# A change to a kernel

A Trainium2 kernel in raw Bass. Each change is traced through the code before it is run; then its result is given, and at the end why.

## The inputs

From the reference program:

~~~python
D_MODEL = 1024
BATCH = 1
SEQ = 256
DEPTH = 2
GRID_W = 64
CTX_LEN = 256
N_MIXERS = 4
HEAD_DIM = 64
ATTN_SCALE = HEAD_DIM ** -0.5
ROPE_THETA = 10000.0
NORM_EPS = 1e-6
Q_BLOCK = 128
N_MOD = 6
DA_HEADS = D_MODEL // (2 * HEAD_DIM)
NA_HEADS = D_MODEL // HEAD_DIM
NA_ROWS_MAX = 8
NA_COLS = 16
LRU_WIDTH = D_MODEL
LRU_BLOCK = 256
LRU_BLOCKS = LRU_WIDTH // LRU_BLOCK
LRU_CONV = 4
LRU_C = 8.0
GQA_Q_HEADS = D_MODEL // HEAD_DIM
GQA_KV_HEADS = GQA_Q_HEADS // 4
D_FF = 4 * D_MODEL
N_FOX = 6
N_DSA = 5
N_SB = 5
N_IDX_HEADS = 8
IDX_DIM = 64
TOPK_MAX = 256
N_MEM = 256
N_CA_HEADS = 4
CA_HEAD_DIM = 128
D_FF_2 = 2816
N_BRANCH = 3
HALF_STEP = 0.5
FGATE_BIAS_OFFSET = 3.0
FOX_W = N_FOX * HEAD_DIM
DSA_W = N_DSA * HEAD_DIM
SB_W = N_SB * HEAD_DIM
CA_W = N_CA_HEADS * CA_HEAD_DIM
IN_SPLITS = (3 * FOX_W, N_FOX, 3 * DSA_W, N_IDX_HEADS * IDX_DIM, IDX_DIM, N_IDX_HEADS, 3 * SB_W, N_BRANCH * D_MODEL)
_drawn_inputs = setup_inputs
def setup_inputs(seed=0):
    out = dict(first_inputs(seed))
    for name, value in second_inputs(seed + 1).items():
        if name != "x":
            out[name + "_2"] = value
    return out
def setup_inputs(seed=0):
    import zlib
    import numpy as np
    out = dict(_drawn_inputs(seed))
    spreads = {}
    factors = {'norm1_g': 6.374,
     'norm2_g': 3.005,
     'a_q_norm_g': 8.0,
     'a_k_norm_g': 8.0,
     'a_lambda_q1': 4.54,
     'a_lambda_k1': 5.833,
     'a_lambda_q2': 4.504,
     'a_lambda_k2': 5.464,
     'a_subln_g': 5.749,
     'b_q_norm_g': 8.0,
     'b_k_norm_g': 8.0,
     'b_rpb': 8.0,
     'ffn1_norm_2': 4.157,
     'mix_norm_2': 2.883,
     'b_fgate_2': 49.704,
     'ca_norm_2': 8.0,
     'mem_norm_2': 8.0,
     'ffn2_norm_2': 5.457,
     'final_norm_2': 7.895}
    for name, (base, spread) in spreads.items():
        noise = np.random.default_rng([zlib.crc32(name.encode()), seed]).standard_normal(out[name].shape)
        drawn = base * np.exp(spread * noise) if base else spread * noise
        out[name] = jnp.asarray(drawn.astype(out[name].dtype))
    for name, factor in factors.items():
        out[name] = (out[name] * factor).astype(out[name].dtype)
    return out
~~~

## The kernel

This version passes the check below. Parts that the changes do not touch are left out, as marked.

~~~python
import math
from contextlib import ExitStack
import numpy as np
import concourse.bass as bass
from concourse import mybir
F32 = mybir.dt.float32
F32R = mybir.dt.float32r
I32 = mybir.dt.int32
ALU = mybir.AluOpType
ACT = mybir.ActivationFunctionType
P = 128
D = 1024
KT = D // P
S = 256
CTX = slice(0, S)
LAT = slice(S, 2 * S)
ALL = slice(0, 2 * S)
DEPTH = 2
HEAD = 64
GRID_W = 64
FF1 = 4 * D
FF2 = 2816
N_MOD = 6
MOD_BLOCKS = N_MOD * D // 256
# ... lines 25 to 31 stand in the diff
NA_COLS, NA_ROWS_MAX = 16, 8
RPB_R, RPB_C = 2 * NA_ROWS_MAX - 1, 2 * NA_COLS - 1
N_FOX, N_DSA, N_SB, N_IDX = 6, 5, 5, 8
# ... lines 35 to 51 left out
RING = 3
SPLIT = 2
SLOT = 2048
ARENA = 225 * 1000
CHUNK = 4
BANKS = 4
MEMORY_CHUNK = 3
ROWS = {}
def _rows():
    n = 0
    for name, count in (("norm1", 16), ("norm2", 16), ("bmod", 96), ("ffn1", 16), ("mix", 16),
                        ("ca", 16), ("mem", 16), ("ffn2", 16), ("final", 8), ("aq", 1), ("ak", 1), ("bq", 1), ("bk", 1),
                        ("subln", 1)):
        ROWS[name] = n
        n += count
    return n
N_ROWS = _rows()
CONST = {}
def constant_pack():
    parts = []
    def put(name, a):
        full = np.zeros((P, a.shape[1]), np.float32)
        full[: a.shape[0]] = a
        CONST[name] = (sum(x.shape[1] for x in parts), a.shape[1])
        parts.append(full)
# ... lines 77 to 89 stand in the diff
            pb[b + i + 32, b + i] = -1.0
# ... lines 91 to 103 stand in the diff
    put("ncausal", np.where(t[None, None, :] <= tok[:, :, None], 0.0, NEG).reshape(P, 2 * S))
    qc, kc = p % GRID_W, t % GRID_W
    start = np.clip(qc - NA_COLS // 2, 0, GRID_W - NA_COLS)
# ... lines 107 to 138 stand in the diff
    def more(self, sem, n=1):
        self.count[sem.name] = self.count.get(sem.name, 0) + n
        return self.count[sem.name]
# ... lines 142 to 148 left out
NEAR_STEPS = [(pair, t) for pair in range(NA_HEADS // 2) for t in range(2)]
# ... lines 150 to 165 left out
def search_part(i):
    return divmod(i, 4) if i < 8 else None
# ... lines 168 to 176 stand in the diff
    ctx = ExitStack()
    with ctx:
        start = (nc.sbuf_base + 31) // 32 * 32
        here, where = [start], {}
        ctx.enter_context(nc.sbuf_tensor("arena", [P, ARENA // 4], F32))
        def over(name, shape, at, dt=F32):
# ... lines 183 to 190 left out
        def sem(name):
            sems[name] = ctx.enter_context(nc.semaphore(name))
            return sems[name]
        XT = place("XT", [P, KT, 2 * S])
# ... lines 195 to 198 left out
        BIG = place("BIG", [P, 14336])
# ... lines 200 to 206 left out
        con = place("con", [P, PACK.shape[1]])
        cols = place("cols", [P, N_ROWS])
        MOD = place("MOD", [P, DEPTH, N_MOD * KT, 2])
        AM = place("AM", [P, 2, KT, 2])
        gq = place("gq", [P, 6])
        lamt = place("lamt", [P, 8])
        bfg = place("bfg", [P, DEPTH, N_FOX])
        RS = place("RS", [P, 2 * S])
        RM = place("RM", [P, S])
        XQ = place("XQ", [P, 2, 2 * S])
# ... lines 217 to 222 left out
        TMP = place("TMP", [P, 2, 512])
# ... lines 224 to 238 left out
        def C(name):
            a, n = CONST[name]
            return con[:, a:a + n]
        def big(at, tiles, width):
            return BIG[:, at:at + tiles * width].rearrange("p (t n) -> p t n", n=width)
        xtok = big(0, 4, D)
        rowc = big(11264, 1, P)
        rowt = big(4096, 2, P)
# ... lines 247 to 255 stand in the diff
        bias = [(x if c < 2 else x.rearrange("p a b -> p (a b)")).rearrange("p (t h k) -> p t h k", t=2, h=4)
                for c, x in enumerate(bias)]
        FQ, FK, FV = big(0, 3, S), big(768, 3, S), big(1536, 2, FOX_W)
# ... lines 259 to 272 left out
        def bias_rows(c):
            out = []
            for t in range(2):
                for r in range(2):
                    at = 4 * c * RPB_R * RPB_C + (NA_ROWS_MAX - 1 - 2 * t - r) * RPB_C + NA_COLS - 1
# ... lines 278 to 286 left out
        O_AT = {"fox": 0, "dsa": 3, "sb": 6, "near": 0, "mem": 0}
        M_AT = (9, 10, 11, 12, 13, 14, 15, 8)
        pa = [ctx.enter_context(nc.psum_tensor(f"pa{i}", [P, 512], F32)) for i in range(BANKS)]
        pv = [ctx.enter_context(nc.psum_tensor(f"pv{i}", [P, 512], F32)) for i in range(BANKS)]
# ... lines 291 to 296 stand in the diff
        w_split = sem("w_split")
        t_ready = sem("t_ready")
        hi_ready = sem("hi_ready")
# ... lines 300 to 305 stand in the diff
        tok_in = sem("tok_in")
        mem_in = sem("mem_in")
# ... lines 308 to 311 left out
        c_ready = sem("c_ready")
# ... lines 313 to 321 left out
        lam_p = sem("lam_p")
        lam_e = sem("lam_e")
# ... lines 324 to 350 left out
        WHOLE = slice(0, P)
# ... lines 352 to 355 left out
            block_of(tiles, n, (0, tiles, 0, n, WHOLE, w[:, c0:c0 + n].rearrange("(t p) n -> p t n", p=P)), split=split)
        def by_columns(w, c0, c1, n=256, split=True):
# ... lines 358 to 364 stand in the diff
            if i == 0:
                by_columns(I["w_mod"][0], 0, FIRST_MOD * 256, 256, False)
                later = [columns_of_modulation(m) for m in range(LATER_MOD)]
# ... lines 368 to 394 left out
        def head_out(w, heads, last=slice(0, HEAD)):
# ... lines 396 to 452 left out
        done = {}
        def col(name, k, n=1):
            return cols[:, ROWS[name] + k:ROWS[name] + k + n]
# ... lines 456 to 483 left out
        for name, key in (("norm1", "norm1_g"), ("norm2", "norm2_g"), ("bmod", "b_mod"), ("ffn1", "ffn1_norm_2"),
                          ("mix", "mix_norm_2"), ("ca", "ca_norm_2"), ("mem", "mem_norm_2"), ("ffn2", "ffn2_norm_2"),
                          ("subln", "a_subln_g")):
            put_rows(name, I[key].rearrange("l (k p) -> (l k) p", p=P))
        put_rows("final", I["final_norm_2"].rearrange("(k p) -> k p", p=P))
        for name, key in (("aq", "a_q_norm_g"), ("ak", "a_k_norm_g"), ("bq", "b_q_norm_g"), ("bk", "b_k_norm_g")):
# ... lines 490 to 492 left out
        ROW_LOADS = len(row_loads)
# ... lines 494 to 496 left out
        block = ctx.enter_context(nc.Block())
        @block.tensor
        def _(pe):
            seen = Seen()
            state = {"block": 0, "raw": 0, "split": 0, "used": 0}
            def mm(o, lhsT, rhs, start, stop, full=None):
                m = nc.tensor.matmul(o, lhsT=lhsT, rhs=rhs, start=start, stop=stop)
                if full is not None:
                    m.then_inc(full, 1)
# ... lines 506 to 523 left out
            def used(pool, key, block=None):
                done[state["block"] if block is None else block] = (pool.full, pool.nth(key))
# ... lines 526 to 592 left out
            def norm(key, tcols):
                N = tcols.stop - tcols.start
                group(A, key, lambda b: b[:, 0:N],
                      [(C("ones")[:, 0:P], squares(k)[:, 0:N], lambda: pe.wait_ge(sq_ready, seen.more(sq_ready)))
                       for k in range(KT)])
            def turn_in(key, tok, tiles):
                for k in range(KT):
                    if V.taken():
                        pe.wait_ge(v_free, V.taken())
                    b = V.take((key, k))
                    for t in range(tiles):
                        turn(b[:, t * P:(t + 1) * P], tok[:, t, k * P:(k + 1) * P], v_full if t == tiles - 1 else None)
            def turn_rows(key, rows):
                if V.taken():
                    pe.wait_ge(v_free, V.taken())
# ... lines 608 to 655 stand in the diff
                        for m in range(2 if kind == "diff" else 1):
                            pairs = scores(*todo[i], m)
                            if V.taken():
                                pe.wait_ge(v_free, V.taken())
                            b = V.take((tag, "S", i, m))
                            for j, (q, k, *where) in enumerate(pairs):
                                last = j == len(pairs) - 1
# ... lines 663 to 720 left out
            def first_layer(i):
# ... lines 722 to 727 left out
                for j in range(order + 2):
                    if j < order:
                        if j % 2 == 0:
                            wh, wl = split_slot()
                            at = state["block"]
# ... lines 733 to 744 left out
                    if 0 <= j - 1 < order:
                        c = tiles[j - 1][1]
                        n = c.stop - c.start
                        pe.wait_ge(a_free, A.nth(("qk", i, j - 1)))
                        group(A, ("qs", i, j - 1), lambda b: b[:, 0:n], [(C("block"), SQ[:, (j - 1) % 2, 0:n], None)])
                    if j >= order:
                        tokens_major(A, ("v", i, j - order), split_slot(), CTX_TOKS + LAT_TOKS)
                    if j >= 2 and i == 0:
# ... lines 753 to 758 stand in the diff
                    if i == 0:
                        next_modulation(order + n)
                if i == 0:
                    pe.wait_ge(q_ready, seen.more(q_ready, order))
                    todo = units("diff")
                    pe.wait_ge(a_free, A.nth((("v", i, 3), 3)))
                    def head_sums(step_):
                        h = head_norm(step_, 8)
                        if h is not None:
                            pe.wait_ge(o_sq, seen.more(o_sq))
                            group(A, ("os", i, h), lambda b: b[:, 0:512], [(C("ones")[:, 0:P], SQ[:, h % 2, :], None)])
# ... lines 770 to 775 stand in the diff
                              lambda h, t: Va[:, t, h * P:(h + 1) * P], P, lambda h: slice(0, P), behind=head_sums)
                    N, tc = 512, ALL
                    src = ht(ALL)
# ... lines 779 to 782 left out
                else:
                    pe.wait_ge(qn_ready, seen.more(qn_ready, order))
                    pe.wait_ge(a_free, A.nth((("v", i, 3), 3)))
# ... lines 786 to 789 left out
                for n in range(4):
                    if n == 0 and i == 0:
# ... lines 792 to 797 stand in the diff
                        pe.wait_ge(mem_in, 16)
                        turn_in("m", memtok, 2)
# ... lines 800 to 810 left out
            def ffn(l, which):
# ... lines 812 to 826 left out
                for n in range(KT):
# ... lines 828 to 830 left out
                    for r in range(2):
# ... lines 832 to 842 left out
                        else:
                            m.then_inc(v_full, 1)
# ... lines 845 to 851 left out
            def rotate(tag, j, x):
                pe.wait_ge(a_free, A.nth((tag, j)))
# ... lines 854 to 859 stand in the diff
                section_values(("fv", l))
                tag = ("dsa", l)
# ... lines 862 to 868 left out
                pe.wait_ge(a_free, A.nth(((("dsa", l), "qk"), 2)))
# ... lines 870 to 1013 left out
        def _(act):
            seen = Seen()
            steps = [0]
            def step(ins):
                steps[0] += 1
                ins.then_inc(act_step, 1)
                act.wait_ge(act_step, steps[0])
            qn_base = [0]
            prepared = [0]
            def prepare(parts=(0, 1)):
                p = prepared[0]
                if p == len(splits):
                    return
                prepared[0] += parts[-1]
                i = splits[p]
                if parts[0] == 0:
                    act.wait_ge(w_ready[i % RING], loaded(i))
                    if p >= SPLIT:
                        full, value = done[splits[p - SPLIT]]
                        act.wait_ge(full, value)
                for half in parts:
                    for rows, a, b in halves_of(i)[half]:
                        ins = nc.scalar.activation(Wh[rows, p % SPLIT, a:b], ring[rows, i % RING, a:b], ACT.Copy)
                    ins.then_inc(w_hi, 1)
# ... lines 1038 to 1062 left out
            def shifted(shift, tcols, layer):
                for k in range(KT):
                    act.wait_ge(t_ready, seen.more(t_ready))
                    for half, w in halves(tcols):
                        ins = nc.scalar.activation(HTh[:, k, half], TMP[:, k % 2, half], ACT.Identity,
                                                   bias=MOD[:, layer, shift * KT + k, w:w + 1])
                    ins.then_inc(hi_ready, 1)
            def norm(key, tcols, root, shift=None, mean=XQ[:, 0, :], split=False, layer=0, rest=False):
                N = tcols.stop - tcols.start
                act.wait_ge(a_full, A.nth(key))
                b = A.bank(key)
                inverse_root(root[:, 0:N], mean[:, 0:N], b[:, 0:N], D)
                if rest:
                    prepare((1,))
                if shift is not None:
                    shifted(shift, LAT if key == ("n1", 1) else tcols, layer)
                elif split:
                    for k in range(KT):
                        rounded(quarter(HTh, X_AT + k), TMP[:, k % 2, 0:S])
            def halves(tcols):
                return [x for x in ((CTX, 1), (LAT, 0)) if tcols in (x[0], ALL)]
            def copy(key, dst, src, scale=1.0, func=ACT.Copy):
# ... lines 1085 to 1102 stand in the diff
                    if i < len(todo):
                        n = todo[i][2]
                        for m in range(maps):
                            act.wait_ge(v_free, V.nth((tag, "S", i, m)))
                            nc.scalar.activation(Pb[:, i % 3 * 2 + m, 0:n], Lb[:, i % 2 * 2 + m, 0:n], ACT.Exp,
                                                 bias=nm[:, i % 2, m:m + 1], scale=-1.0,
# ... lines 1109 to 1115 left out
            def near_attention(tag):
                for s in range(len(NEAR_STEPS) + 2):
                    if s < len(NEAR_STEPS):
                        for m in range(2):
                            act.wait_ge(v_free, V.nth((tag, "S", s, m)))
                            nc.scalar.activation(Pb[:, s % 3 * 2 + m, :], Lb[:, s % 2 * 2 + m, :], ACT.Exp,
                                                 bias=nm[:, s % 2, m:m + 1], scale=-1.0,
# ... lines 1123 to 1126 left out
            def first_layer(i):
                if i == 0:
# ... lines 1129 to 1138 stand in the diff
                for j in range(len(tiles) + 1):
                    if i and 1 <= j <= KT:
                        act.wait_ge(ct_ready, j)
                        nc.scalar.activation(HTh[:, j - 1, CTX], TMP[:, (j - 1) % 2, CTX], ACT.Copy).then_inc(ch_rounded, 1)
                    for t in ((0, 1) if j == 0 else (j,) if 1 < j < len(tiles) else ()):
                        dst, c, _ = tiles[t]
                        n = c.stop - c.start
                        act.wait_ge(a_full, A.nth(("qk", i, t)))
# ... lines 1147 to 1149 left out
                        nc.scalar.activation(SQ[:, t % 2, 0:n], made, ACT.Square).then_inc(a_free, 1)
                        if t % 2:
                            prepare()
                    if j >= 1:
                        c = tiles[j - 1][1]
                        n = c.stop - c.start
                        act.wait_ge(a_full, A.nth(("qs", i, j - 1)))
                        b = A.bank(("qs", i, j - 1))
# ... lines 1158 to 1173 stand in the diff
                        h = head_norm(step_, 7)
                        if h is not None:
                            act.wait_ge(v_free, V.nth((("att", i), "O", 4 * h + 3)))
                            nc.scalar.activation(SQ[:, h % 2, :], Oa[:, h, :], ACT.Square).then_inc(o_sq, 1)
                        h = head_norm(step_, 9)
                        if h is not None:
# ... lines 1180 to 1188 stand in the diff
                        if h is not None:
                            rounded(HTh[:, h, :], TMP[:, h % 2, :])
# ... lines 1191 to 1381 left out
                attention(("mem", l), "mem", units("mem"), after=lambda i: queries((2, 3)) if i == 1 else None)
                scaled_block(("co", l))
# ... lines 1384 to 1399 stand in the diff
                ffn(l, 1)
                mixer(l)
# ... lines 1402 to 1408 left out
        def _(dve):
# ... lines 1410 to 1412 left out
            def step(ins):
                steps[0] += 1
                ins.then_inc(dve_step, 1)
                dve.wait_ge(dve_step, steps[0])
            def halves(tcols):
                return [x for x in ((CTX, 1), (LAT, 0)) if tcols in (x[0], ALL)]
            def copy_in(key, dst, src, lo=None):
                dve.wait_ge(v_full, V.nth(key))
                b = V.bank(key)
                ins = v.tensor_copy(dst, src(b))
                if lo is not None:
                    step(ins)
                    ins = v.tensor_tensor(lo, src(b), dst.bitcast(F32), ALU.subtract)
                ins.then_inc(v_free, 1)
            prepared = [0]
            def prepare(parts=(0, 1)):
                p = prepared[0]
                if p == len(splits):
                    return
                prepared[0] += parts[-1]
                i = splits[p]
                for half in parts:
                    dve.wait_ge(w_hi, 2 * p + half + 1)
                    for rows, a, b in halves_of(i)[half]:
                        ins = v.tensor_tensor(Wl[rows, p % SPLIT, a:b], ring[rows, i % RING, a:b],
                                              Wh[rows, p % SPLIT, a:b].bitcast(F32), ALU.subtract)
                    ins.then_inc(w_split, 1)
# ... lines 1440 to 1443 left out
            def turn_in(key, tiles):
                for k in range(KT):
                    copy_in((key, k), XT[:, k, 0:tiles * P], lambda b: b[:, 0:tiles * P])
            def parameters():
                dve.wait_ge(const_in, 16)
                dve.wait_ge(small_in, SMALL_LOADS * 16)
                step(v.tensor_tensor_reduce(lamj, lamv[:, 0, :], lamv[:, 1, :], 1.0, 0.0, ALU.mult, ALU.add, lamt[:, 0:1]))
                v.tensor_tensor_reduce(lamj, lamv[:, 2, :], lamv[:, 3, :], 1.0, 0.0, ALU.mult, ALU.add,
                                       lamt[:, 1:2]).then_inc(lam_p, 1)
                for j in range(2):
                    n = min(P, N_ROWS - j * P)
                    copy_in(("rows", j), cols[:, j * P:j * P + n], lambda b: b[:, 0:n])
# ... lines 1456 to 1480 stand in the diff
                    for w in range(2):
                        step(v.scalar_tensor_tensor(AM[:, which, :, w], MOD[:, i, at * KT:(at + 1) * KT, w], 1.0,
# ... lines 1483 to 1487 left out
            def root(key, r, N, mean=XQ[:, 0, :]):
                dve.wait_ge(a_free, A.nth(key))
                newton(r[:, 0:N], mean[:, 0:N], NT[:, 0:N])
            def normed(terms, shift):
                for k in range(KT + 1):
                    if k < KT:
                        for half, gain, r in terms:
                            ins = v.scalar_tensor_tensor(TMP[:, k % 2, half], XT[:, k, half], gain(k), r, ALU.mult, ALU.mult)
# ... lines 1496 to 1516 left out
            def norm(key, name, k0):
                root(key, RS, S)
                normed_quarters(LAT, lambda k: col(name, k0 + k), RS[:, 0:S], X_AT)
# ... lines 1520 to 1538 left out
            def zeros(n):
                z = C("zero")
                return bass.AP(tensor=z.tensor, offset=z.offset, ap=[list(z.ap[0]), [0, n]])
# ... lines 1542 to 1604 left out
            def rotated(x, m, key, cos, sin):
# ... lines 1606 to 1608 left out
                v.tensor_tensor(T2[0:m, :], b[0:m, 0:S], sin[0:m, :], ALU.mult).then_inc(v_free, 1)
                dve.wait_ge(v_free, V.nth(key))
                v.tensor_tensor(x, T1[0:m, :], T2[0:m, :], ALU.add).then_inc(q_ready, 1)
                dve.wait_ge(q_ready, seen.more(q_ready))
            def first_layer(i):
# ... lines 1614 to 1616 left out
                else:
                    gains(1, 0, 1)
# ... lines 1619 to 1624 stand in the diff
                    normed([(LAT, lambda k: AM[:, 0, k, 0:1], RS[:, LAT])], lambda k, half: MOD[:, i, k, 0:1])
                    prepare((1,))
                tiles = qk_tiles(i)
                for j in range(len(tiles) + 1):
                    if j < len(tiles):
# ... lines 1630 to 1634 left out
                        dve.wait_ge(a_free, A.nth(("qs", i, j)))
# ... lines 1636 to 1639 left out
                    if i == 0 and j >= 1:
                        rotated(tiles[j - 1][0][:, LAT], P, ("qr", i, j - 1), C("cos"), C("sin"))
                for _ in range(4 if i else 2):
# ... lines 1643 to 1649 stand in the diff
                        if h is not None:
                            r = RQ[:, h % 2, :]
                            dve.wait_ge(a_free, A.nth(("os", i, h)))
# ... lines 1653 to 1659 left out
                            prepare()
                    attention(("att", i), "diff", todo, lambda h, t, n: zeros(n), 1.0,
# ... lines 1662 to 1668 stand in the diff
                    near_attention(("att", i))
                    N, tc = S, LAT
# ... lines 1671 to 1869 left out
            def cross(l):
# ... lines 1871 to 1878 left out
                for k in range(KT):
                    residual(lambda k: (("co", l), k), 1.0, [k])
# ... lines 1881 to 1886 stand in the diff
                magic = 1.5 * 2.0 ** 23
                step(v.tensor_scalar(T1, T2, 1.0 / (2 * pi), None, ALU.mult))
# ... lines 1889 to 1896 left out
                cos, sin = C("cos"), C("sin")
# ... lines 1898 to 1915 left out
        def _(pool):
# ... lines 1917 to 1920 left out
            def step(ins):
                steps[0] += 1
                ins.then_inc(pool_step, 1)
                pool.wait_ge(pool_step, steps[0])
            def context_norm():
# ... lines 1926 to 1933 left out
                for k in range(KT + 1):
                    if k < KT:
# ... lines 1936 to 1939 left out
                        g.tensor_scalar(u, u, AM[:, 0, k, 1:2], MOD[:, 1, k, 1:2], ALU.mult, ALU.add).then_inc(ct_ready, 1)
# ... lines 1941 to 1945 left out
            nc.gpsimd.memset(cT, 0.0).then_inc(c_zero, 1)
            for tile, p0, n, lo, hi, src in row_loads:
                pool.dma_start(rowt[p0:p0 + n, tile, lo:hi], src).then_inc(rows_in, 16)
# ... lines 1949 to 1955 stand in the diff
                for dst, src in bias_rows(c):
# ... lines 1957 to 1979 left out
                        nc.gpsimd.tensor_tensor(z, z, C("before"), ALU.mult).then_inc(z_one, 1)
# ... lines 1981 to 1984 left out
                        nc.gpsimd.tensor_tensor(w, w, C("before"), ALU.mult).then_inc(z_att, 1)
# ... lines 1986 to 1990 left out
        def _(sp):
            sp.dma_start(con[:, 0:P], I["pack"][:, 0:P]).then_inc(ident_in, 16)
            sp.dma_start(rowc[0:KT, 0, :], I["c"].rearrange("l (k p) -> (l k) p", p=P)).then_inc(cond_in, 16)
            sp.dma_start(rowc[KT:2 * KT, 0, :], I["c_ctx"].rearrange("(k p) -> k p", p=P)).then_inc(cond_in, 16)
            for i, (_, tiles, width, parts) in enumerate(blocks):
                if i >= RING:
                    if blocks[i - RING][0]:
                        sp.wait_ge(w_split, 2 * (splits.index(i - RING) + 1))
                    else:
                        full, value = done[i - RING]
                        sp.wait_ge(full, value)
# ... lines 2002 to 2007 stand in the diff
                        for dst, src in bias_rows(c):
                            sp.dma_start(dst, src).then_inc(bias_late[c - 2], 16)
            sp.wait_ge(a_free, A.nth(("out", 1, 1)))
            sp.dma_start(out[0].rearrange("(t p) d -> p t d", p=P), otok[:, :, :]).then_inc(out_done, 16)
            sp.wait_ge(out_done, 16)
# ... lines 2013 to 2033 left out
~~~

## The check

Each version is built for the chip and then run in the instruction-level simulator with its race detector on. The run must end, and the outputs must be finite and agree with the reference within bounds. A version can fail by a data race, a semaphore race, a deadlock, NaN or inf, wrong values, a read of memory that it has not written, or a refusal by the build. The simulator fills memory that was never written with NaN and refuses most reads of bytes that still belong to an earlier tile.

## Change 1, to the kernel above

~~~diff
--- before.py
+++ after.py
@@ -25,7 +25,6 @@
 FIRST_MOD = 2 * D // 256
 LATER_MOD = DEPTH * MOD_BLOCKS - FIRST_MOD
 QK_MOD = 20
-X_AFTER = 2
 EPS = 1e-6
 DA_HEADS = D // (2 * HEAD)
 NA_HEADS = D // HEAD
@@ -77,13 +76,22 @@
     p = np.arange(P)
     put("ident", np.eye(P))
     put("ones", np.ones((P, S)))
-    put("minus", -np.ones((P, P)))
     put("block", (p[:, None] // HEAD == p[None, :] // HEAD) * 1.0)
     pa = np.zeros((P, P))
     for i in range(0, P, 2):
         pa[i + 1, i] = -1.0
         pa[i, i + 1] = 1.0
     put("pairs", pa)
+    t = np.arange(S)
+    nf = HEAD // 4
+    inv = np.float32(10000.0) ** (-np.arange(nf, dtype=np.float32) / np.float32(nf))
+    ang = np.concatenate([(t // GRID_W).astype(np.float32)[:, None] * inv, (t % GRID_W).astype(np.float32)[:, None] * inv], -1)
+    pair = (p % HEAD) // 2
+    put("cos", np.cos(ang.astype(np.float32)).T[pair])
+    put("sin", np.sin(ang.astype(np.float32)).T[pair])
+    put("zero", np.zeros((P, 1)))
+    put("eps", np.full((P, 1), EPS))
+    put("minus", -np.ones((P, P)))
     pb = np.zeros((P, P))
     for b in range(0, P, HEAD):
         for i in range(HEAD // 2):
@@ -91,13 +99,6 @@
             pb[b + i, b + i + 32] = 1.0
     put("halves", pb)
     put("later", (p[:, None] > p[None, :]) * 1.0)
-    t = np.arange(S)
-    nf = HEAD // 4
-    inv = np.float32(10000.0) ** (-np.arange(nf, dtype=np.float32) / np.float32(nf))
-    ang = np.concatenate([(t // GRID_W).astype(np.float32)[:, None] * inv, (t % GRID_W).astype(np.float32)[:, None] * inv], -1)
-    pair = (p % HEAD) // 2
-    put("cos", np.cos(ang.astype(np.float32)).T[pair])
-    put("sin", np.sin(ang.astype(np.float32)).T[pair])
     tok = np.stack([p, p + P], 1)
     put("upto", (p[:, None] <= p[None, :]) * 1.0)
     put("before", (tok[:, :, None] < t[None, None, :]).reshape(P, 2 * S) * 1.0)
@@ -107,32 +108,36 @@
     inside = (kc[None, :] >= start[:, None]) & (kc[None, :] < start[:, None] + NA_COLS)
     back = p // GRID_W * GRID_W + GRID_W - 1 - qc
     put("ncol", np.where(inside, 0.0, NEG)[back])
-    put("zero", np.zeros((P, 1)))
-    put("fold", (p[:, None] % 32 == np.arange(2)[None, :]) * 1.0)
-    put("eps", np.full((P, 1), EPS))
     half = HEAD // 2
     freq = np.power(np.float32(10000.0), -np.arange(half, dtype=np.float32) * np.float32(2.0 / HEAD)).astype(np.float32)
     put("freq", freq[p % half][:, None])
     return np.concatenate(parts, 1).astype(np.float32)
 PACK = constant_pack()
+LATE_CONST = CONST["minus"][0]
 class Pool:
     def __init__(self, banks, full, free):
         self.banks, self.full, self.free = banks, full, free
         self.n, self.emptied, self.where = 0, 0, {}
+        self.width, self.order, self.last = BANKS, [], {}
+    def following(self):
+        return (self.order[-1] + 1) % self.width if self.order else 0
     def take(self, key):
         assert key not in self.where, key
         t = self.where[key] = self.n
         self.n += 1
-        return self.banks[t % BANKS]
+        at = self.following()
+        self.order.append(at)
+        self.last[at] = t
+        return self.banks[at]
     def taken(self):
-        return max(0, self.n - BANKS + 1)
+        return self.last.get(self.following(), -1) + 1
     def nth(self, key):
         return self.where[key] + 1
     def bank(self, key):
         t = self.where[key]
         assert t == self.emptied, (key, t, self.emptied)
         self.emptied += 1
-        return self.banks[t % BANKS]
+        return self.banks[self.order[t]]
 class Seen:
     def __init__(self):
         self.count = {}
@@ -168,9 +173,13 @@
 def modulation_step(i):
     places = (0, 1, 3, 5, 6)
     n = QK_MOD + i // 8 * 5 + (places.index(i % 8) if i % 8 in places else -99)
-    return n if QK_MOD <= n <= LATER_MOD else None
-def later_modulation(m):
-    return divmod(FIRST_MOD + m, MOD_BLOCKS)
+    return n if QK_MOD <= n < LATER_MOD else None
+MOD_GROUPS = ((0, FIRST_MOD), (FIRST_MOD, 16), (FIRST_MOD + 16, 16), (FIRST_MOD + 32, 8))
+MOD_COPIED = {18: 2, 32: 3}
+MOD_FOLDED = {18: 2, 34: 3}
+MOD_ADDED = {2: 1, 23: 2, 36: 3}
+def modulation_group(n):
+    return next((g, n - first) for g, (first, count) in enumerate(MOD_GROUPS) if first <= n < first + count)
 HEAD_NORM_STEPS = 4 * DA_HEADS + 9
 OUT_SPLITS = (4 * DA_HEADS + 2, 4 * DA_HEADS + 6)
 def program(nc, I, out):
@@ -247,9 +256,10 @@
         lamv = big(4352, 4, HEAD)
         lamj = BIG[:, 4608:4608 + HEAD]
         posi = over("posi", [P, S], where["BIG"] + 4 * 12032, I32)
-        modrow = big(5120, FIRST_MOD, 256)
         modtwo = big(12288, 2, 256)
-        cT = big(12800, KT, 32)
+        cT = big(12800, KT, 64)
+        fold = BIG[:, 13312:13344]
+        modt = big(13344, 2, 64)
         Qa, Ka, Va = big(0, 8, 512), big(4096, 8, 512), big(8192, 4, D)
         Qn = big(0, 8, S)
         bias = [BIG[:, 2048:4096], BIG[:, 12288:14336], HTf[:, 4:8, :], Oa[:, 4:8, :]]
@@ -291,6 +301,7 @@
         a_full, a_free = sem("a_full"), sem("a_free")
         v_full, v_free = sem("v_full"), sem("v_free")
         A, V = Pool(pa, a_full, a_free), Pool(pv, v_full, v_free)
+        mod_sum = pa[BANKS - 1]
         w_ready = [sem(f"w_ready{i}") for i in range(RING)]
         w_used = sem("w_used")
         w_hi = sem("w_hi")
@@ -300,6 +311,11 @@
         lo_ready = sem("lo_ready")
         ident_in = sem("ident_in")
         const_in = sem("const_in")
+        const_late = sem("const_late")
+        mod_used = sem("mod_used")
+        mod_copied = sem("mod_copied")
+        mod_turned = sem("mod_turned")
+        mod_added = sem("mod_added")
         small_in = sem("small_in")
         cond_in = sem("cond_in")
         rows_in = sem("rows_in")
@@ -358,7 +374,7 @@
             for c in range(c0, c1, n):
                 columns(w, c, n, split)
         def columns_of_modulation(m):
-            layer, n = later_modulation(m)
+            layer, n = divmod(FIRST_MOD + m, MOD_BLOCKS)
             return I["w_mod"][layer], n * 256
         def first_weights(i):
             w = I["a_w_qkv" if i == 0 else "b_w_qkv"][0]
@@ -608,48 +624,45 @@
                 n = rows.shape[0]
                 m = nc.tensor.transpose(V.take(key)[:, 0:n], rows, C("ident")[0:n, 0:n])
                 m.then_inc(v_full, 1)
-            def condition_rows(pool, key):
+            def modulation_block(n):
                 w = raw_slot()
-                if pool.taken():
-                    pe.wait_ge(pool.free, pool.taken())
-                b = pool.take(key)
+                g, at = modulation_group(n)
+                if g and at == 0:
+                    pe.wait_ge(mod_copied, g)
+                last = at == MOD_GROUPS[g][1] - 1
                 for k in range(KT):
                     j = k % 4
-                    m = nc.tensor.matmul(b[32 * j:32 * j + 32, 0:256], lhsT=cT[:, k, :], rhs=w[:, k, :],
-                                         start=k < 4, stop=k >= 4)
-                m.then_inc(pool.full, 1)
-                used(pool, key)
+                    m = nc.tensor.matmul(mod_sum[32 * j:32 * j + 32, 0:256], lhsT=cT[:, k, 30 - 2 * at:62 - 2 * at],
+                                         rhs=w[:, k, :], start=at == 0 and k < 4, stop=last and k >= 4)
+                m.then_inc(mod_used, 1)
+                done[state["block"]] = (mod_used, n + 1)
+            def fold_group(g):
+                pe.wait_ge(mod_copied, g + 1)
+                if A.taken():
+                    pe.wait_ge(a_free, A.taken())
+                b = A.take(("modt", g))
+                n = 2 * MOD_GROUPS[g][1]
+                for j in range(2):
+                    mm(b[:, n * j:n * j + n], modtwo[:, g % 2, j * P:(j + 1) * P], fold[:, 0:n],
+                       True, True, a_full if j else None)
             def modulation(i):
+                A.width = BANKS - 1
                 pe.wait_ge(v_free, V.nth("cond"))
-                for n in range(FIRST_MOD):
-                    condition_rows(V, ("modr", i, n))
-                    if n == X_AFTER:
-                        pe.wait_ge(const_in, 16)
-                        pe.wait_ge(rows_in, ROW_LOADS * 16)
-                        for j in range(2):
-                            turn_rows(("rows", j), rowt[0:min(P, N_ROWS - j * P), j, :])
-                        pe.wait_ge(tok_in, 4 * 16)
-                        turn_in("x", xtok, 4)
-                    if n == X_AFTER + 3:
-                        norm(("n1", i), ALL)
-                if V.taken():
-                    pe.wait_ge(v_free, V.taken())
-                b = V.take(("mod", i))
-                pe.wait_ge(v_free, V.nth(("modr", i, FIRST_MOD - 1)))
-                for n in range(2 * KT):
-                    mm(b[:, 2 * n:2 * n + 2], modrow[:, n // 2, n % 2 * P:n % 2 * P + P], C("fold"), True, True,
-                       v_full if n == 2 * KT - 1 else None)
+                pe.wait_ge(tok_in, 4 * 16)
+                turn_in("x", xtok, 4)
+                for n in range(2):
+                    modulation_block(n)
+                pe.wait_ge(const_in, 16)
+                norm(("n1", i), ALL)
+                modulation_block(2)
+                pe.wait_ge(rows_in, ROW_LOADS * 16)
+                for j in range(2):
+                    turn_rows(("rows", j), rowt[0:min(P, N_ROWS - j * P), j, :])
+                for n in range(3, FIRST_MOD):
+                    modulation_block(n)
+                fold_group(0)
             def next_modulation(n):
-                if n < LATER_MOD:
-                    condition_rows(A, ("modr", n))
-                if n:
-                    pe.wait_ge(a_free, A.nth(("modr", n - 1)))
-                    if A.taken():
-                        pe.wait_ge(a_free, A.taken())
-                    b = A.take(("modt", n - 1))
-                    for j in range(2):
-                        mm(b[:, 2 * j:2 * j + 2], modtwo[:, (n - 1) % 2, j * P:(j + 1) * P], C("fold"), True, True,
-                           a_full if j else None)
+                modulation_block(FIRST_MOD + n)
             def attention(tag, kind, todo, scores, values, dv, o_rows, also=lambda i: None, behind=lambda i: None):
                 for i in range(len(todo) + 3):
                     if i < len(todo):
@@ -753,6 +766,8 @@
                         pe.wait_ge(qn_ready, seen.more(qn_ready))
                         group(V, ("qr", i, j - 2), lambda b: b[:, 0:S], [(C("pairs"), tiles[j - 2][0][:, LAT], None)])
                     if i == 0:
+                        if j == order:
+                            fold_group(1)
                         next_modulation(j)
                 for n in range(2, 4):
                     tokens_major(A, ("v", i, n), split_slot(), CTX_TOKS + LAT_TOKS)
@@ -770,6 +785,8 @@
                         n = modulation_step(step_)
                         if n is not None:
                             next_modulation(n)
+                        if step_ in MOD_FOLDED:
+                            fold_group(MOD_FOLDED[step_])
                     attention(("att", i), "diff", todo,
                               lambda h, t, n, m: [(Qa[m * HEAD:(m + 1) * HEAD, h, t * P:(t + 1) * P],
                                                    Ka[m * HEAD:(m + 1) * HEAD, h, 0:n])],
@@ -792,6 +809,9 @@
                         linear(V, ("o", i), 0, (0, P), src, N, True, between=last_sums)
                     else:
                         linear(V, ("o", i), 2 * n, (0, P), src, N)
+                if i == 0:
+                    pe.wait_ge(mod_copied, len(MOD_GROUPS))
+                    A.width = BANKS
                 norm(("n2", i), tc)
                 for c in range(FF1 // P // CHUNK + 1):
                     if i == DEPTH - 1 and c == MEMORY_CHUNK:
@@ -854,6 +874,7 @@
                 n = x.shape[0]
                 group(V, (tag, j, "r"), lambda b: b[0:n, 0:S], [(C("halves")[0:n, 0:n], x, None)])
             def mixer(l):
+                pe.wait_ge(const_late, 16)
                 norm(("mix", l), LAT)
                 for n in range(3):
                     linear(A, ("fqk", l), 2 * n, (0, P), hx, S, n == 0)
@@ -1085,18 +1106,19 @@
                 act.wait_ge(a_full, A.nth(key))
                 b = A.bank(key)
                 nc.scalar.activation(dst, src(b), func, scale=scale).then_inc(a_free, 1)
-            def next_modulation(n):
-                if n < LATER_MOD:
-                    copy(("modr", n), modtwo[:, n % 2, :], lambda b: b[:, 0:256])
-                if n:
-                    act.wait_ge(a_full, A.nth(("modt", n - 1)))
-                    b = A.bank(("modt", n - 1))
-                    layer, block = later_modulation(n - 1)
-                    for j in range(2):
-                        t = 2 * block + j
-                        ins = nc.scalar.activation(MOD[:, layer, t, :], b[:, 2 * j:2 * j + 2], ACT.Identity,
-                                                   bias=col("bmod", layer * N_MOD * KT + t))
-                    ins.then_inc(a_free, 1)
+            def copy_group(g):
+                first, count = MOD_GROUPS[g]
+                act.wait_ge(mod_used, first + count)
+                if g >= 2:
+                    act.wait_ge(a_full, A.nth(("modt", g - 2)))
+                nc.scalar.activation(modtwo[:, g % 2, :], mod_sum[:, 0:256], ACT.Copy).then_inc(mod_copied, 1)
+            def copy_folded(g):
+                act.wait_ge(a_full, A.nth(("modt", g)))
+                b = A.bank(("modt", g))
+                if g >= 2:
+                    act.wait_ge(mod_added, g - 1)
+                n = 2 * MOD_GROUPS[g][1]
+                nc.scalar.activation(modt[:, g % 2, 0:2 * n], b[:, 0:2 * n], ACT.Copy).then_inc(a_free, 1)
             def attention(tag, kind, todo, also=lambda i: None, after=lambda i: None):
                 maps = 2 if kind == "diff" else 1
                 for i in range(len(todo) + 2):
@@ -1129,10 +1151,14 @@
                     log_exp_table()
                     for k in range(KT):
                         square(k, ALL, ("x", k))
+                    act.wait_ge(const_in, 16)
                     norm(("n1", i), ALL, RS)
-                    for _ in range(SPLIT):
-                        prepare()
+                    prepare()
+                    copy_folded(0)
                     shifted(0, ALL, i)
+                    prepare()
+                    act.wait_ge(lam_p, seen.more(lam_p))
+                    nc.scalar.activation(lamt[:, 2:4], lamt[:, 0:2], ACT.Exp).then_inc(lam_e, 1)
                 else:
                     norm(("n1", i), ALL, RS, 0, mean=PT[:, 1, :], layer=i, rest=True)
                 tiles = qk_tiles(i)
@@ -1158,16 +1184,16 @@
                         if j >= 3:
                             act.wait_ge(qn_ready, qn_base[0] + j - 2)
                         inverse_root(RQ[:, (j - 1) % 2, 0:n], XQ[:, (j - 1) % 2, 0:n], b[:, 0:n], HEAD)
-                    if i == 0 and j < len(tiles):
-                        next_modulation(j)
+                if i == 0:
+                    copy_group(1)
                 qn_base[0] += len(tiles)
                 for n in range(4):
                     for t in range(4):
                         copy((("v", i, n), t), Va[:, t, n * 256:(n + 1) * 256], lambda b: b[:, 0:256])
+                    if i == 0 and n == 0:
+                        copy_folded(1)
                     if i or n < 2:
                         prepare()
-                    if i == 0:
-                        next_modulation(len(tiles) + n)
                 if i == 0:
                     todo = units("diff")
                     def head_norms(step_):
@@ -1180,9 +1206,10 @@
                             act.wait_ge(a_full, A.nth(("os", i, h)))
                             b = A.bank(("os", i, h))
                             inverse_root(RQ[:, h % 2, :], XQ[:, h % 2, :], b[:, 0:512], P)
-                        n = modulation_step(step_ - 1)
-                        if n is not None:
-                            next_modulation(n)
+                        if step_ - 1 in MOD_FOLDED:
+                            copy_folded(MOD_FOLDED[step_ - 1])
+                        if step_ in MOD_COPIED:
+                            copy_group(MOD_COPIED[step_])
                         if step_ in OUT_SPLITS:
                             prepare()
                         h = head_norm(step_, 11)
@@ -1384,16 +1411,13 @@
             src = [I[x][0].rearrange("(t p) d -> p t d", p=P) for x in ("ctx", "x")]
             for t in range(4):
                 nc.scalar.dma_start(xtok[:, t, :], src[t // 2][:, t % 2, :]).then_inc(tok_in, 16)
-            nc.scalar.dma_start(con[:, P:], I["pack"][:, P:]).then_inc(const_in, 16)
+            nc.scalar.dma_start(con[:, P:LATE_CONST], I["pack"][:, P:LATE_CONST]).then_inc(const_in, 16)
             act.wait_ge(v_full, V.nth("cond"))
             b = V.bank("cond")
             act.wait_ge(c_zero, 1)
-            nc.scalar.activation(cT[:, :, 0], b[:, 0:KT], ACT.Silu).then_inc(c_ready, 1)
+            nc.scalar.activation(cT[:, :, 30], b[:, 0:KT], ACT.Silu).then_inc(c_ready, 1)
             act.wait_ge(c_ready, 1)
-            nc.scalar.activation(cT[:, :, 1], b[:, KT:2 * KT], ACT.Silu).then_inc(v_free, 1)
-            act.wait_ge(const_in, 16)
-            act.wait_ge(lam_p, seen.more(lam_p))
-            nc.scalar.activation(lamt[:, 2:4], lamt[:, 0:2], ACT.Exp).then_inc(lam_e, 1)
+            nc.scalar.activation(cT[:, :, 31], b[:, KT:2 * KT], ACT.Silu).then_inc(v_free, 1)
             for i in range(DEPTH):
                 first_layer(i)
             for l in range(DEPTH):
@@ -1456,25 +1480,35 @@
                 dve.wait_ge(v_free, V.nth(("rows", 1)))
                 for j, (name, f) in enumerate((("aq", SCALE), ("ak", 1.0), ("bq", SCALE), ("bk", 1.0), ("subln", 1.0 - LAM_INIT))):
                     step(v.tensor_scalar(gq[:, j:j + 1], col(name, 0), f, None, ALU.mult))
+            def mixing_factor():
                 dve.wait_ge(lam_e, seen.more(lam_e))
                 step(v.tensor_tensor(lamt[:, 4:5], lamt[:, 3:4], lamt[:, 2:3], ALU.subtract))
                 step(v.tensor_scalar(lamt[:, 5:6], lamt[:, 4:5], -LAM_INIT, None, ALU.add))
+            def add_group(g):
+                first, count = MOD_GROUPS[g]
+                layer, block = divmod(first, MOD_BLOCKS)
+                bias_ = ROWS["bmod"] + layer * N_MOD * KT
+                dve.wait_ge(a_free, A.nth(("modt", g)))
+                for j in range(2):
+                    for w in range(2):
+                        at, end = 2 * block + j, 2 * (block + count)
+                        ins = v.tensor_tensor(MOD[:, layer, at:end:2, w],
+                                              modt[:, g % 2, 2 * count * j + w:2 * count * (j + 1):2],
+                                              cols[:, bias_ + at:bias_ + end:2], ALU.add)
+                ins.then_inc(mod_added, 1)
+                dve.wait_ge(mod_added, g + 1)
             def modulation():
-                for n in range(FIRST_MOD):
-                    copy_in(("modr", 0, n), modrow[:, n, :], lambda b: b[:, 0:256])
-                    if n == X_AFTER:
-                        parameters()
-                        turn_in("x", 4)
-                    if n == X_AFTER + 4:
-                        root(("n1", 0), RS, 2 * S)
-                for _ in range(SPLIT):
-                    prepare()
-                dve.wait_ge(v_full, V.nth(("mod", 0)))
-                b = V.bank(("mod", 0))
-                n = 2 * KT
-                v.tensor_tensor(MOD[:, 0, 0:n, 0], b[:, 0:2 * n:2], col("bmod", 0, n), ALU.add)
-                v.tensor_tensor(MOD[:, 0, 0:n, 1], b[:, 1:2 * n:2], col("bmod", 0, n), ALU.add).then_inc(v_free, 1)
-                dve.wait_ge(v_free, V.nth(("mod", 0)))
+                dve.wait_ge(ident_in, 16)
+                step(v.tensor_tensor(fold, con[:, 0:32], con[:, 32:64], ALU.add))
+                step(v.tensor_tensor(fold, fold, con[:, 64:96], ALU.add))
+                step(v.tensor_tensor(fold, fold, con[:, 96:128], ALU.add))
+                turn_in("x", 4)
+                root(("n1", 0), RS, 2 * S)
+                parameters()
+                dve.wait_ge(mod_used, FIRST_MOD)
+                v.tensor_copy(modtwo[:, 0, :], mod_sum[:, 0:256]).then_inc(mod_copied, 1)
+                prepare()
+                add_group(0)
             def gains(i, *norms):
                 for which in norms:
                     name, at = (("norm1", 1), ("norm2", 4))[which]
@@ -1619,6 +1653,7 @@
                     v.tensor_copy(gq[:, 5:6], gq[:, 4:5]).then_inc(am_ready, 1)
                 if i == 0:
                     norm_mod(("n1", i), ALL, 0, i)
+                    prepare()
                 else:
                     dve.wait_ge(a_free, A.nth(("n1", i)))
                     newton(RS[:, LAT], PT[:, 1, LAT], NT[:, LAT])
@@ -1643,7 +1678,10 @@
                     prepare()
                 if i == 0:
                     todo = units("diff")
+                    mixing_factor()
                     def head_norms(step_):
+                        if step_ in MOD_ADDED:
+                            add_group(MOD_ADDED[step_])
                         if step_ == OUT_SPLITS[0]:
                             prepare()
                         h = head_norm(step_, 10)
@@ -1662,7 +1700,6 @@
                               lambda h, t: (slice(0, P), Oa[:, h, t * P:(t + 1) * P]), head_norms)
                     for step_ in range(len(todo) + 3, HEAD_NORM_STEPS):
                         head_norms(step_)
-                    dve.wait_ge(a_free, A.nth(("modt", LATER_MOD - 1)))
                     gains(0, 1)
                     N, tc = 512, ALL
                 else:
@@ -1881,6 +1918,7 @@
                     follow((("co", l), k), "ffn2", l, k)
             def angles():
                 pi = math.pi
+                dve.wait_ge(const_late, 16)
                 dve.wait_ge(pos_in, 16)
                 step(v.tensor_copy(T1, posi[:, :]))
                 step(v.tensor_scalar(T2, T1, C("freq"), None, ALU.mult))
@@ -1949,7 +1987,7 @@
             for j, name in enumerate(("a_lambda_q1", "a_lambda_k1", "a_lambda_q2", "a_lambda_k2")):
                 pool.dma_start(lamv[:, j, :], spread(I[name], [[1, HEAD]])).then_inc(small_in, 16)
             pool.dma_start(bfg[:, :, :], spread(I["b_fgate_2"], [[N_FOX, DEPTH], [1, N_FOX]])).then_inc(small_in, 16)
-            pool.wait_ge(const_in, 16)
+            pool.wait_ge(const_late, 16)
             pool.wait_ge(v_free, V.nth((("dn", 0, FF1 // P // CHUNK - 1), KT - 1)))
             context_norm()
             for c in range(2):
@@ -2002,6 +2040,8 @@
                 slot = ring[:, i % RING, 0:tiles * width].rearrange("p (t n) -> p t n", n=width)
                 for t0, m, c0, n, rows, src in parts:
                     sp.dma_start(slot[rows, t0:t0 + m, c0:c0 + n], src).then_inc(w_ready[i % RING], 16)
+                if i == FIRST_MOD + 1:
+                    sp.dma_start(con[:, LATE_CONST:], I["pack"][:, LATE_CONST:]).then_inc(const_late, 16)
                 if i in late_bias:
                     sp.wait_ge(a_full, A.nth((("v", 1, 3), 3)))
                     for c in (2, 3):
~~~

### Trace

1. Hunks in order.
- `X_AFTER` removed.
- Pack reordered: "minus" onward goes behind `LATE_CONST`; "fold" dropped.
- `Pool` gains `width`, `order`, `last`.
- `modulation_step` uses `<`; `MOD_GROUPS` and three step tables added.
- BIG: `modrow` gone; `cT` 12800..13312, `fold` 13312..13344, `modt` 13344..13472.
- `mod_sum = pa[3]`; five new semaphores.
- PE: `modulation_block`, `fold_group`, width 3 and back to 4, `const_late` wait.
- ACT: `copy_group`, `copy_folded`, split constant load, `cT` columns 30/31, lambda Exp moved.
- DVE: `mixing_factor`, `add_group`, `fold` built, one `prepare` moved.
- POOL waits on `const_late`; SP issues the late load.

2. Counts. MOD_BLOCKS = 24, FIRST_MOD = 8, LATER_MOD = 40. Groups cover blocks 0-7, 8-23 (layer 0), 24-39 and 40-47 (layer 1): 48 blocks. `modulation_step` gives 20..24 at steps 0,1,3,5,6 and 39 at step 30; step 32 gives 40, now None. QK_MOD = 20 = (order+2) + 2 gives order = 16.

3. Values. `cT[:, k, 30-2at:62-2at]` puts c at stationary column 2at, so at output partition 32j+2at, and c_ctx at the next one; at = 15 gives slice 0:32. The other columns are zero from `memset(cT, 0.0)`. `fold[p, c]` sums four identity slices, so it is 1 where p%32 == c and adds the four quadrants. `b[:, n*j + 2at + w]` is read as `modt[2*count*j + w : ... : 2]` into t = 2(block+at)+j, count elements on each side. Width 2n is at most 64, which is `modt`'s row.

4. Accumulation. `start` is set for at == 0, k < 4, once per quadrant. The Trainium skill, PSUM — Partial Sum Buffer, states that the first-matmul flag clears bits only for the bank and the quadrants written, so the four quadrant groups do not disturb each other. `A.width = 3` is set before any printed take of A, so no other group lands in pa[3]. Width returns to 4 behind `wait_ge(mod_copied, 4)`.

5. Pool. With width 4, take t ≥ 4 waits last+1 = t-3, the old value. After widening, a last bank 2 is followed by bank 3 with `taken()` = 0, and the `mod_copied` ≥ 4 wait covers that write. Does width 3 deadlock? Each `group` holds one A bank that ACT frees in key order; `linear` lies in omitted lines.

6. A order. PE takes n1, modt0, qk/qs, modt1 (at j = 16, after `tokens_major` v0), v1..v3, modt2 at step 18 and modt3 at step 34. ACT banks n1, modt0, ..., the v0 copies, `copy_folded(1)`, v1; then modt g one step later, after that step's "os". The orders agree as far as `head_norm`, which is left out, allows.

7. `mod_copied`. DVE gives 1, ACT gives 2, 3, 4. Can increments swap? ACT's first needs `mod_used` ≥ 24, which needs block 8, which waits `mod_copied` ≥ 1. Each value has one source.
Block 24 (j = 16) waits ≥ 2. `copy_group(1)` follows ACT's loop, whose last need is ("qs",0,15), issued by PE at j = 16 before `fold_group(1)`. No cycle forms.
Block 39 is n = 31, step 17 (20+10+places.index(1)); `copy_group(2)` is ACT step 18; block 40 is PE step 19 and waits ≥ 3. ACT step 18 needs S(18), issued by PE before `behind(18)`. Block 47 is step 30; copy at ACT step 32, fold at 34. Every wait is reachable.

8. Reuse of `modtwo` and `modt`. `copy_group(2)` overwrites `modtwo[0]` after `a_full` ≥ nth(modt0), the completion of fold 0's last matmul. `copy_folded(2)` waits `mod_added` ≥ 1 and `copy_folded(3)` ≥ 2; DVE adds group 1 at step 2. Both write-after-read pairs close on those lines.

9. `fold`. DVE writes it with `step` after `ident_in`. PE reads it after `mod_copied` ≥ 1, incremented by a later DVE copy. Ordered. In BIG it overlaps only `bias[1]` (12288..14336) among the names whose place is printed; POOL loads that after a wait on ("dn",0,last), long after `add_group(3)`.

10. `xtok` (0..4096) and `rowt` (4096..4352) are consumed by PE transposes before qk matmuls fill `Qa` and `Ka`. V order is cond, x0-7, rows on both PE and DVE (`turn_in`, `root`, `parameters`). `add_group(0)` reads `cols` after `parameters` waits `v_free` ≥ nth(rows,1).

11. The moved lambda Exp reads `lamt[:, 0:2]` after `lam_p` and writes 2:4; `mixing_factor` waits `lam_e` before attention. `lamv` and `lamj` sit inside `Ka` (4352..4672). DVE's last read is in `parameters`; ACT writes `Ka` only after the Exp's `lam_p` wait. Closed by that wait.

12. MOD readers. ACT `shifted(0)` waits `t_ready`, raised by `norm_mod` after `add_group(0)`'s self-wait. `gains(0,1)` lost its `a_free` wait but is DVE code behind `add_group(3)` at step 36 < HEAD_NORM_STEPS = 41. ACT and POOL reads of later MOD columns come behind DVE signals raised afterwards.

13. Prepare counts. ACT: SPLIT = 2 calls before, two now. DVE: two before, two now. Is there a cycle? ACT `prepare` 0, `copy_folded(0)`, `shifted`, `prepare` 1; DVE `prepare` 0, `add_group(0)`, `norm_mod`, `prepare` 1. ACT's `prepare` 0 waits for ring block 8, which SP loads after `done[5]` = (`mod_used`, 6). PE reaches block 5 needing only `rows_in` and `v_free` from the x copies. `done` still maps each raw block to a completion count, n+1.

14. Constants. Early: ones, block, pairs, cos, sin, zero, eps. ACT waits `const_in` before `norm`, PE before `norm`, DVE in `parameters`. Does `root`, now ahead of `parameters`, lack a wait? It waits `a_free` from ACT, behind ACT's `const_in` wait. Late: minus, halves, later, upto, before, ncausal, ncol, freq. PE waits in `mixer`, DVE in `angles`, POOL before `context_norm`. "ncol" belongs to the layer-1 neighbourhood attention, before `mixer`; its reader is not printed. POOL's `context_norm` signals `ct_ready` to ACT, whose output feeds PE and DVE in layer 1, so any reader there follows `const_late`. POOL's own use of late constants follows its `const_late` wait.

15. Bank conflicts on pa[3]. DVE's copy runs after `mod_used` ≥ 8 and before block 8's wait releases; ACT's copies sit likewise between `mod_used` and the next group's at == 0 wait. No overlap of engines on that bank. `start_`-less matmuls spread over time in one bank are legal, and DVE's single PSUM input is too.

16. Weighing. No fault was followed to a failure. The riskiest new access is PE restarting `mod_sum` while the previous group is being copied, closed by `pe.wait_ge(mod_copied, g)`. Residual risk lies in omitted readers of late constants and the three-bank A pool. A pass is expected.

Verdict before the run: it passes the check (chance of passing: 77 in 100).

### Result

The version passed the check.

## Why change 1 passed

A near version failed with a data race:

~~~text
PsumBankConflict: PSUM bank conflict (core 0): DVE READ(pa3) and the earlier PE WRITE(pa3) both use PSUM bank 3, partitions 0-31, and nothing orders them: the earlier instruction is PE instruction #1090 and engine DVE is only synchronized with PE instructions through #1085.
Prior Instruction I-1358 :  PE Matmult out=[dt.float32@pa3_set:[[512, 32], [1, 256]]] in=[dt.float32@ring_59_set+5120:[[6144, 128], [1, 256]], dt.float32@BIG_54_set+13076:[[14336, 128], [1, 32]]] start_tensor_calc=False stop_tensor_calc=False tile_size=(128, 32) tile_position=(0, 0) 
[cut]
~~~

From that version to this one (the hunks that bear on the fault; 6 others are left out):

~~~diff
--- before.py
+++ after.py
@@ -638,10 +639,11 @@
             def fold_group(g):
                 pe.wait_ge(mod_copied, g + 1)
-                if g:
-                    pe.wait_ge(mod_free, g)
+                if A.taken():
+                    pe.wait_ge(a_free, A.taken())
+                b = A.take(("modt", g))
                 n = 2 * MOD_GROUPS[g][1]
                 for j in range(2):
-                    mm(mod_sum[:, 256 + 32 * j:256 + 32 * j + n], modtwo[:, g % 2, j * P:(j + 1) * P], fold[:, 0:n],
-                       True, True, mod_folded if j else None)
+                    mm(b[:, n * j:n * j + n], modtwo[:, g % 2, j * P:(j + 1) * P], fold[:, 0:n],
+                       True, True, a_full if j else None)
             def modulation(i):
                 A.width = BANKS - 1
@@ -1109,6 +1111,13 @@
                 act.wait_ge(mod_used, first + count)
                 if g >= 2:
-                    act.wait_ge(mod_folded, g - 1)
+                    act.wait_ge(a_full, A.nth(("modt", g - 2)))
                 nc.scalar.activation(modtwo[:, g % 2, :], mod_sum[:, 0:256], ACT.Copy).then_inc(mod_copied, 1)
+            def copy_folded(g):
+                act.wait_ge(a_full, A.nth(("modt", g)))
+                b = A.bank(("modt", g))
+                if g >= 2:
+                    act.wait_ge(mod_added, g - 1)
+                n = 2 * MOD_GROUPS[g][1]
+                nc.scalar.activation(modt[:, g % 2, 0:2 * n], b[:, 0:2 * n], ACT.Copy).then_inc(a_free, 1)
             def attention(tag, kind, todo, also=lambda i: None, after=lambda i: None):
                 maps = 2 if kind == "diff" else 1
@@ -1475,13 +1489,13 @@
                 layer, block = divmod(first, MOD_BLOCKS)
                 bias_ = ROWS["bmod"] + layer * N_MOD * KT
-                dve.wait_ge(mod_folded, g + 1)
+                dve.wait_ge(a_free, A.nth(("modt", g)))
                 for j in range(2):
                     for w in range(2):
                         at, end = 2 * block + j, 2 * (block + count)
                         ins = v.tensor_tensor(MOD[:, layer, at:end:2, w],
-                                              mod_sum[:, 256 + 32 * j + w:256 + 32 * j + 2 * count:2],
+                                              modt[:, g % 2, 2 * count * j + w:2 * count * (j + 1):2],
                                               cols[:, bias_ + at:bias_ + end:2], ALU.add)
-                ins.then_inc(mod_free, 1)
-                dve.wait_ge(mod_free, g + 1)
+                ins.then_inc(mod_added, 1)
+                dve.wait_ge(mod_added, g + 1)
             def modulation():
                 dve.wait_ge(ident_in, 16)
~~~

The tightest place is `mod_sum = pa[BANKS - 1]`, which PE writes over many blocks while other engines must read results out of it. The Trainium skill, PSUM — Partial Sum Buffer, states the rule: two engines on one bank and 32-partition quadrant collide even at different columns, so the guard goes by bank. The message agrees with it.

The near version folded into `mod_sum[:, 256 + 32 * j:256 + 32 * j + n]`, and `add_group` read those columns on DVE behind `mod_folded`. For that bank, the next group's matmuls into columns 0:256 wait only on `mod_copied`, which rises before the fold. I-1358 writes 32 partitions by 256 columns of pa3 with both flags false. Its stationary offset 13076 = 12800 + 4·64 + 20 gives k = 4 and at = 5. Its ring offset 5120 = 2·2048 + 4·256 puts the block in ring slot 2. With this version's block order, block 13 has index 17, also slot 2, but `add_group(1)` stands behind a fold that PE issues after block 13. Block 29 comes after 8 first blocks, 12 split blocks and 21 later modulation blocks, so its index is 41 (slot 2). The write is therefore most likely block 29, of group 2, which PE issues at attention step 1. The DVE read is then most likely `add_group(1)`, which `MOD_ADDED` places at step 2, with DVE synchronized only through #1085. It cannot be `add_group(0)`, because the qk matmuls before block 8 need the norm that DVE computes after `add_group(0)`. The printed message does not name the DVE instruction.

Here `b = A.take(("modt", g))` puts the fold in a pool bank, `copy_folded` moves it to `modt` in SBUF, and `add_group` reads SBUF. The printed readers left on pa[3] during the groups are the copies into `modtwo`. Each stands behind `mod_used`, and PE restarts the bank only after `pe.wait_ge(mod_copied, g)`. No chip run is shown.

The trace in hindsight. The forecast was right. Step 15 decided it: every printed read of pa[3] sits between a `mod_used` wait and the next group's `mod_copied` wait. Step 4 kept pool groups off that bank. The trace did not single out the fold's move to an A bank as what keeps DVE's `add_group` off pa[3], though step 6 followed those takes.

A recount bears out the numbers of step 7. Step 13 is false where it says that PE reaches block 5 "needing only `rows_in` and `v_free` from the x copies": block 5 also stands behind the `tok_in` and `const_in` waits and behind `norm(("n1", i), ALL)`, whose matmuls wait for ACT's `sq_ready`. Its conclusion holds all the same, because ACT issues those squares and waits for `const_in` before its `prepare` 0.

Steps 5, 6, 7 and 14 rested on left-out lines (`linear`, `head_norm`, the attention loop order, the "ncol" reader). The pass settles these in the simulator: no deadlock at width 3 and no unordered read of late constants.

To carry over. When a PSUM bank is held as a long-running accumulator, list every engine that touches any column of it and check that each read is ordered against the next group's matmuls by bank and quadrant. Between two engines, disjoint columns of the same bank and quadrant give no protection.
